# A change to a kernel

A Trainium2 kernel in raw Bass. Each change is traced through the code before it is run; then its result is given, and at the end why.

## The inputs

From the reference program:

~~~python
D_MODEL = 1024
BATCH = 1
SEQ = 1024
DEPTH = 1
EPS = 1e-6
RWKV_HEADS = 8
RWKV_HEAD_DIM = 64
D_RWKV = RWKV_HEADS * RWKV_HEAD_DIM
DECAY_LORA = 64
AAA_LORA = 64
GATE_LORA = 128
LN_X_EPS = 64e-5
MLA_HEADS = 8
QK_NOPE_DIM = 64
QK_ROPE_DIM = 32
QK_HEAD_DIM = QK_NOPE_DIM + QK_ROPE_DIM
V_HEAD_DIM = 64
D_MLA = MLA_HEADS * V_HEAD_DIM
Q_LORA = 256
KV_LORA = 128
ROPE_THETA = 10000.0
Q_BLOCK = 128
RWKV_COLS = 3 * D_RWKV + DECAY_LORA + AAA_LORA + GATE_LORA
MLA_COLS = Q_LORA + KV_LORA + QK_ROPE_DIM
N_BRANCHES = 2
D_IN = RWKV_COLS + MLA_COLS + N_BRANCHES * D_MODEL
D_BRANCH = 512
N_GROUPS = 4
EXPERTS_PER_GROUP = 8
N_EXPERTS = N_GROUPS * EXPERTS_PER_GROUP
TOP_K = 2
D_EXPERT = 256
kernel_name = "hybrid_rwkv7_mla_hmoe_adaln_block"
~~~

The reference program's inputs, by name, type and shape:

~~~text
x: float32 [1, 1024, 1024]
c: float32 [1, 1024]
positions: int32 [1, 1024]
w_ada: float32 [1, 1024, 6144]
b_ada: float32 [1, 6144]
g_norm_mix: float32 [1, 1024]
w_in: float32 [1, 1024, 4256]
mu_shift: float32 [1, 1792]
w0: float32 [1, 512]
w_decay_up: float32 [1, 64, 512]
a0: float32 [1, 512]
w_a_up: float32 [1, 64, 512]
w_g_up: float32 [1, 128, 512]
k_k: float32 [1, 512]
k_a: float32 [1, 512]
r_k: float32 [1, 8, 64]
ln_x_w: float32 [1, 512]
ln_x_b: float32 [1, 512]
g_q_a: float32 [1, 256]
w_uq: float32 [1, 256, 768]
g_kv_a: float32 [1, 128]
w_ukv: float32 [1, 128, 1024]
q_norm: float32 [1, 96]
k_norm: float32 [1, 96]
w_branch: float32 [1, 2, 512, 1024]
w_out: float32 [1, 1024, 1024]
g_norm_ffn: float32 [1, 1024]
w_router_group: float32 [1, 1024, 4]
b_router_group: float32 [1, 4]
w_router_expert: float32 [1, 1024, 32]
b_router_expert: float32 [1, 32]
w_e_gate: float32 [1, 32, 1024, 256]
w_e_up: float32 [1, 32, 1024, 256]
w_e_down: float32 [1, 32, 256, 1024]
~~~

## The kernel

This version passes the check below. Parts that the changes do not touch are left out, as marked.

~~~python
import math
from contextlib import ExitStack, contextmanager
import numpy as np
import concourse.bass as bass
from concourse import mybir
P = 128
D = 1024
SEQ = 1024
KD = D // P
NT = SEQ // P
EPS = 1e-6
HEADS = 8
N = 64
D_RWKV = HEADS * N
CT = D_RWKV // P
# ... lines 16 to 22 left out
NE, NG, EPG, FE = 32, 4, 8, 256
B = 3
NW = 3
NBLK = 48
SURE = 2 * SEQ // P
CHUNK = 64
LEVELS = [2, 4, 8, 16, 32]
DECAY = -math.exp(-0.5)
f32r = mybir.dt.float32r
f32 = mybir.dt.float32
i32 = mybir.dt.int32
u32 = mybir.dt.uint32
ALU = mybir.AluOpType
ACT = mybir.ActivationFunctionType
# ... lines 37 to 43 stand in the diff
    _at += _w
NCONST = _at
# ... lines 46 to 60 stand in the diff
    put("ones", 1.0)
    put("keep", np.broadcast_to(t % CHUNK != 0, (P, P)))
    put("freq", (10000.0 ** (-(np.arange(0, ROPE, 2) / ROPE)))[None, :])
    put("iota", np.arange(NBLK + 1)[None, :])
    put("id64", s % N == t[:, :N])
    put("thr", (np.arange(8) * P)[None, :])
    return c
PCOL = {}
_at = 0
for _name, _w in (("mu", RT), ("w0", CT), ("a0", CT), ("k_k", CT), ("k_a", CT), ("r_k", CT), ("ln_w", CT), ("ln_b", CT)):
    PCOL[_name] = (_at, _at + _w)
    _at += _w
NPCOL = _at
def lay_out(inputs):
    a = {n: np.asarray(v) for n, v in inputs.items()}
    o = dict(a)
    cols = [a[n].reshape(-1, P).T for n in
            ("mu_shift", "w0", "a0", "k_k", "k_a", "r_k", "ln_x_w", "ln_x_b")]
    o["pcol"] = np.concatenate(cols, 1)
# ... lines 80 to 86 left out
    o["w_router"] = np.concatenate([a["w_router_group"][0], a["w_router_expert"][0]], 1)\
        .reshape(KD, P, NG + NE).transpose(1, 0, 2)
    o["b_router"] = np.concatenate([a["b_router_group"], a["b_router_expert"]], 1)
    o["qk_gain"] = np.concatenate([a["q_norm"], a["k_norm"]], 1)
# ... lines 91 to 112 left out
def build(nc, x, c, w_ada, b_ada, g_norm_mix, g_norm_ffn, w_decay_up, w_a_up, w_g_up, g_q_a, w_uq, g_kv_a,
# ... lines 114 to 124 left out
    with ctx:
        def sb(st, name, shape, dt=f32):
            return st.enter_context(nc.sbuf_tensor(name, shape, dt))
# ... lines 128 to 152 left out
        ps = ctx.enter_context(nc.psum_tensor("ps", [P, 8, 512], f32))
        cst = sb(ctx, "cst", [P, NCONST])
# ... lines 155 to 159 left out
        YTM = sb(ctx, "YTM", [P, CT, SEQ])
# ... lines 161 to 170 left out
        def C(name):
            a, b = CONST[name]
            return cst[:, a:b]
# ... lines 174 to 179 left out
        class Rows:
# ... lines 181 to 195 left out
            def replicate(self, eng):
                eng.tensor_copy(self.crep[:], csig[:].unsqueeze(2).broadcast_to([P, KD, P])).then_inc(self.rep_s, 1)
# ... lines 198 to 217 left out
        with phase() as st:
# ... lines 219 to 226 left out
            with nc.Block() as block:
                @block.sync
                def _(sp):
# ... lines 230 to 232 left out
                    for dst, src in ((brow, b_ada[:, 0:2 * D]), (gmix, g_norm_mix)):
                        sp.dma_start(dst[:], src.broadcast_to(list(dst.shape))).then_inc(b_in, 16)
# ... lines 235 to 271 left out
        with phase() as st:
            hh = sb(st, "hh", [P, KD, SEQ], f32r)
# ... lines 274 to 292 left out
            with nc.Block() as block:
# ... lines 294 to 321 left out
                def _(act):
# ... lines 323 to 337 left out
                    for t in range(NT):
# ... lines 339 to 341 left out
                        for g in range(2):
                            act.wait_ge(tr, 2 * t + g + 1)
                            ks = slice(4 * g, 4 * g + 4)
# ... lines 345 to 423 left out
                def _(pe):
# ... lines 425 to 435 left out
                    for t in range(NT):
# ... lines 437 to 439 left out
                        for g in range(2):
# ... lines 441 to 444 left out
                            m.then_inc(tr, 1)
# ... lines 446 to 449 left out
                    def column_tile(b):
                        for n in range(2):
                            at = slice(n * 512, (n + 1) * 512)
# ... lines 453 to 473 left out
        with phase() as st:
# ... lines 475 to 482 left out
            with nc.Block() as block:
# ... lines 484 to 536 left out
                def _(pe):
                    pe.wait_ge(up_in, 32)
                    pe.wait_ge(low, 2)
                    for c_ in range(CT):
                        for j, (w, src, done) in enumerate(((wup[0:64], Z(WA)[0:64], dec),
# ... lines 542 to 544 left out
                            for n in range(2):
                                m = nc.tensor.matmul(ps[:, 2 * j + n], w[:, c_ * P:(c_ + 1) * P],
                                                     src[:, n * 512:(n + 1) * 512], start=True, stop=True)
                            m.then_inc(up_mm, 1)
                    for c_ in range(CT):
# ... lines 550 to 554 left out
                        for n in range(2):
                            m = nc.tensor.matmul(ps[:, 6 + n], C("heads"), sq[:, c_ % 2, n * 512:(n + 1) * 512],
                                                 start=True, stop=True)
                        m.then_inc(ss_mm, 1)
                    pe.wait_ge(dec, CT)
                    pe.wait_ge(a_done, CT)
                    rows2.products(pe, 0, CH * KD)
        yrow = YTM[:].rearrange("p c (t n) -> p (c t) n", n=D_RWKV)
        with phase() as st:
            cum = sb(st, "cum", [P, CT, P])
            ex = sb(st, "ex", [P, 4, CT, P])
            nr = sb(st, "nr", [P, CT, 2, P])
            bd = sb(st, "bd", [P, CT, P])
            kd = sb(st, "kd", [P, CT, P])
# ... lines 569 to 583 stand in the diff
            def tok_rows(i, h):
# ... lines 585 to 593 stand in the diff
            NL = len(LEVELS)
# ... lines 595 to 603 stand in the diff
                    def prepare(z, zseq):
                        nc.gpsimd.tensor_copy(vst[:], z(V0)[:, :, zseq]).then_inc(sm["vst"], 1)
                        nc.gpsimd.tensor_tensor(rk[:], z(R0)[:, :, zseq], z(K0)[:, :, zseq], ALU.mult)\
                          .then_inc(sm["pmul"], 1)
                    def ahead(i):
                        n = SEQ + 1
                        return zT[:].rearrange("p a n -> p (a n)")[:, i * n + P:(i + CT) * n + P]\
                            .rearrange("p (a n) -> p a n", n=n)
                    prepare(lambda i: zT[:, i:i + CT], slice(1, P + 1))
                    with pool.Fori(0, NT) as j:
                        def wait(name, n):
                            pool.wait_ge(sm[name], j * PER[name] + n)
                        seq = bass.ds(j * P, P)
                        zseq = bass.ds(j * P + 1, P)
                        pool.wait_ge(over, j + 1)
                        wait("ex", 1)
                        nc.gpsimd.tensor_tensor(ce[:, 0], aa[:, :, seq], ex[:, 3], ALU.mult).then_inc(sm["pmul"], 1)
                        nc.gpsimd.tensor_tensor(ce[:, 1], zT[:, K0:K0 + CT, zseq], ex[:, 3], ALU.mult)\
                          .then_inc(sm["pmul"], 1)
                        wait("ex", 2)
                        for ch in range(2):
                            end = ex[:, 0, :, (ch + 1) * CHUNK - 1:(ch + 1) * CHUNK]
                            nc.gpsimd.tensor_tensor(dg[:, ch], C("id64").unsqueeze(1).broadcast_to([P, CT, N]),
# ... lines 627 to 647 stand in the diff
                        prepare(ahead, zseq)
                @block.scalar
                def _(act):
                    def exponentials():
                        nc.scalar.activation(ex[:, 2:4], ex[:, 2:4], ACT.Exp).then_inc(sm["ex"], 1)
                        nc.scalar.activation(ex[:, 0], cum[:], ACT.Exp).then_inc(sm["ex"], 1)
                        nc.scalar.activation(ex[:, 1], cum[:], ACT.Exp, scale=-1.0).then_inc(sm["ex"], 1)
                    act.wait_ge(sm["pre"], 2)
                    exponentials()
                    with act.Fori(0, NT) as j:
                        def wait(name, n):
                            act.wait_ge(sm[name], j * PER[name] + n)
                        wait("tr", 4)
                        nc.scalar.activation(tok[:].rearrange("p a c n -> p (a c n)"),
                                             ps[:, 1:4].rearrange("p a n -> p (a n)"), ACT.Copy).then_inc(sm["tok"], 1)
                        nc.scalar.activation(nb[:, :, 0], ps[:, 0].rearrange("p (h n) -> p h n", n=N), ACT.Copy)\
                           .then_inc(sm["nb"], 1)
                        wait("bv", 1)
                        nc.scalar.activation(nb[:, :, 1], ps[:, 6].rearrange("p (h n) -> p h n", n=N), ACT.Copy)\
                           .then_inc(sm["bv_ev"], 1)
# ... lines 668 to 680 stand in the diff
                                exponentials()
                        for c_ in range(2):
# ... lines 683 to 693 stand in the diff
                    lw_next = lw_pad[:, P:].rearrange("p (c n) -> p c n", c=CT)
                    def scans(lw_, seq):
                        for c_ in range(CT):
                            nc.vector.tensor_tensor_scan(cum[:, c_], C("keep"),
                                                         lw_[:, c_, seq], 0.0, ALU.mult, ALU.add)\
                              .then_inc(sm["cum"], 1)
                    def exponents(before):
                        nc.vector.tensor_tensor(ex[:, 2], cum[:], before, ALU.subtract).then_inc(sm["pre"], 1)
                        end = chunks(cum[:])[:, :, CHUNK - 1:CHUNK]
                        nc.vector.tensor_tensor(chunks(ex[:, 3]), end.broadcast_to([P, 2 * CT, CHUNK]),
                                                chunks(cum[:]), ALU.subtract).then_inc(sm["pre"], 1)
                    scans(lw, slice(0, P))
                    dve.wait_ge(sm["cum"], CT)
                    exponents(lw[:, :, 0:P])
                    with dve.Fori(0, NT) as j:
                        def wait(name, n):
                            dve.wait_ge(sm[name], j * PER[name] + n)
                        seq = bass.ds(j * P, P)
                        zseq = bass.ds(j * P + 1, P)
                        wait("ex", 1)
                        nc.vector.scalar_tensor_tensor(nr[:, :, 0], kk[:, :, seq], -1.0, ex[:, 2], ALU.mult, ALU.mult)\
                          .then_inc(sm["mul"], 1)
                        wait("ex", 2)
                        nc.vector.tensor_tensor(nr[:, :, 1], zT[:, R0:R0 + CT, zseq], ex[:, 0], ALU.mult)\
                          .then_inc(sm["mul"], 1)
                        wait("ex", 3)
# ... lines 720 to 734 stand in the diff
                        scans(lw_next, seq)
                        wait("cum", PER["cum"] + CT)
                        exponents(lw_next[:, :, seq])
# ... lines 738 to 771 stand in the diff
                            pe.wait_ge(sm[name], j * PER[name] + n)
                        def four_transposes(bank, src):
                            for c_ in range(CT):
                                m = nc.tensor.transpose(ps[:, bank, c_ * P:(c_ + 1) * P], src[:, c_], C("ident"))
                            m.then_inc(sm["tr"], 1)
                        wait("vst", 1)
                        four_transposes(3, vst)
                        wait("pmul", 1)
                        for c_ in range(CT):
                            m = nc.tensor.matmul(ps[:, 4, c_ * P:(c_ + 1) * P], headrk[:, c_], rk[:, c_],
                                                 start=True, stop=True)
                        m.then_inc(sm["bon"], 1)
                        wait("mul", 1)
                        four_transposes(0, nr[:, :, 0])
                        wait("pmul", 3)
# ... lines 787 to 815 stand in the diff
                                    wait("t0_ev", g + 1)
                                else:
# ... lines 818 to 881 stand in the diff
                        wait("st_ev", 2)
                        pe.sem_inc(over, 1)
        kst.close()
        with phase() as st:
            wg = sb(st, "wg", [P, D_RWKV])
            yc = sb(st, "yc", [P, NT, D_RWKV])
            sq = sb(st, "sq4", [P, 2, D_RWKV])
            mean = sb(st, "mean", [P, NT * HEADS])
            var = sb(st, "var", [P, NT * HEADS])
            part = sb(st, "part", [P, 2, CT, P])
            yT = sb(st, "yT", [P, CT, SEQ])
            gffn = sb(st, "gffn", [1, D])
            rows4 = Rows(st, 4 * D, 4)
            wg_in, cent, sq_s, var_s, root, yn, tr, gm, aff, fin, y_out, dch = sems(
                st, "wg_in", "cent", "sq_s", "var_s", "root4", "yn", "tr4", "gm4", "aff", "fin4", "y_out4", "dch4")
            def by_head(ap):
                return ap.rearrange("p (h n) -> p h n", n=N)
            with nc.Block() as block:
# ... lines 900 to 909 left out
                def _(dve):
                    link = Chain(dve, dch)
                    for t in range(NT):
                        hs = slice(t * HEADS, (t + 1) * HEADS)
# ... lines 914 to 926 left out
                    nc.vector.tensor_scalar(var[:], var[:], 1.0 / N, LN_EPS, ALU.mult, ALU.add).then_inc(var_s, 1)
                    dve.wait_ge(root, 1)
                    link(nc.vector.reciprocal(var[:], var[:]))
                    for t in range(NT + 2):
                        if t < NT:
                            hs = slice(t * HEADS, (t + 1) * HEADS)
# ... lines 933 to 954 left out
                def _(act):
# ... lines 956 to 962 left out
                    for t in range(NT):
                        act.wait_ge(tr, t + 1)
# ... lines 965 to 970 left out
                def _(pe):
# ... lines 972 to 974 left out
                    for t in range(NT):
# ... lines 976 to 982 left out
                        m.then_inc(tr, 1)
# ... lines 984 to 990 left out
        with ExitStack() as st5:
            qkT = sb(st5, "qkT", [P, QK, SEQ])
            vv = sb(st5, "vv", [P, NT, HEADS, N])
            with phase() as st:
# ... lines 995 to 1019 left out
                with nc.Block() as block:
                    @block.sync
                    def _(sp):
                        sp.dma_start(zm[:].rearrange("p t n -> p (t n)"), zm_dram).then_inc(m_in, 16)
                        sp.dma_start(posi[:], pos).then_inc(m_in, 16)
                        sp.dma_start(g_row[:].rearrange("p a n -> p (a n)"),
                                     qk_gain.broadcast_to([P, 2 * QKD])).then_inc(m_in, 16)
                        sp.dma_start(g_lat[:, 0:Q_LORA], g_q_a.broadcast_to([P, Q_LORA])).then_inc(m_in, 16)
                        sp.dma_start(g_lat[:, Q_LORA:], g_kv_a.broadcast_to([P, KV_LORA])).then_inc(m_in, 16)
# ... lines 1029 to 1032 left out
                        for a_ in range(free.shape[0]):
                            sp.dma_start(free[a_], zrow[:].unsqueeze(1).broadcast_to([P, 8, D])).then_inc(z_out, 16)
                        sp.wait_ge(z_out, 16 * free.shape[0])
                    @block.gpsimd
                    def _(pool):
# ... lines 1038 to 1044 left out
                        def rope_keys(t):
                            if t >= QB:
                                pool.wait_ge(trq, 4 * (t - QB + 1))
                            nc.gpsimd.tensor_copy(
                                qk[:, t % QB, HEADS:, N:QKD],
                                zm[:, t, Q_LORA + KV_LORA:].unsqueeze(1).broadcast_to([P, HEADS, ROPE])).then_inc(pe_ev, 1)
# ... lines 1051 to 1113 left out
                    def _(dve):
# ... lines 1115 to 1122 left out
                        for i, shift in enumerate((0.0, 0.25)):
# ... lines 1124 to 1127 left out
                            src = ang[:]
                            for part_ in two_pi_parts():
                                link(nc.vector.scalar_tensor_tensor(trig[:, i], turns[:], -part_, src,
                                                                    ALU.mult, ALU.add))
                                src = trig[:, i]
# ... lines 1133 to 1241 left out
            with phase() as st:
# ... lines 1243 to 1254 left out
                with nc.Block() as block:
                    @block.tensor
                    def _(pe):
                        def scores(n):
# ... lines 1259 to 1261 left out
                            bank = 2 * (n % 2)
# ... lines 1263 to 1267 left out
                            at = (i % 4) * P
                            o = ps[:, bank + i // 4, at:at + P]
                            nc.tensor.matmul(o, q, kT_[:, i * P:(i + 1) * P], start=True, stop=False)
                            nc.tensor.matmul(o, C("ident"), C("causal"), start=False, stop=True).then_inc(s_mm, 1)
# ... lines 1272 to 1310 left out
                    def _(act):
                        for n, (h, i) in enumerate(items):
# ... lines 1313 to 1315 left out
                            bank = 2 * (n % 2)
# ... lines 1317 to 1326 left out
                    def _(dve):
                        def peak(n):
                            h, i = items[n]
                            dve.wait_ge(s_mm, n + 1)
                            bank = 2 * (n % 2)
# ... lines 1332 to 1364 left out
        with phase() as st:
            M = alias("M", [P, 2, KD, SEQ])
            G = sb(st, "G", [P, 2, KD, SEQ])
            hs = alias("hs", [P, 2, KD, SEQ])
# ... lines 1369 to 1373 left out
            hh, hl = hs[:, 0], hs[:, 1]
# ... lines 1375 to 1378 left out
            PIECE = 2
# ... lines 1380 to 1392 left out
            with nc.Block() as block:
                @block.sync
                def _(sp):
                    def gate_weights(i, br):
                        src = w_gates[bass.ds(i + br * KD, 1)].rearrange("a p k n -> (a p) (k n)")
                        sp.dma_start(wraw[:, br], src).then_inc(w_in[br], 16)
                    def branch_weights(i, b):
                        src = w_br[bass.ds(i, 1)].rearrange("a p b k n -> (a p) (b k n)")
                        sp.dma_start(wraw[:, b], src).then_inc(w_in[b], 16)
                    gate_weights(0, 0)
                    for j in range(KD // PIECE):
                        rows = slice(PIECE * j, PIECE * (j + 1))
# ... lines 1405 to 1424 left out
                def _(pe):
                    def gate_tile(i, br, first):
# ... lines 1427 to 1429 left out
                        for k in range(KD):
# ... lines 1431 to 1433 left out
                            for n in range(2):
                                at = slice(n * 512, (n + 1) * 512)
# ... lines 1436 to 1443 left out
                    def branch_tile(i, b, first):
                        pe.wait_ge(w_lo, 2 * i + (b + 1 + N_GATES))
                        for br, mov in enumerate(((yh, yl), (vh, v_lo7))):
# ... lines 1447 to 1452 left out
                            for n in range(2):
                                at = slice(n * 512, (n + 1) * 512)
# ... lines 1455 to 1465 left out
                    for t in range(NT):
                        if t >= 4:
                            pe.wait_ge(o_ev, t - 3)
                        rows = slice(t * P, (t + 1) * P)
                        for k in range(KD):
# ... lines 1471 to 1473 left out
                            for n in range(2):
                                at = slice(n * 512, (n + 1) * 512)
# ... lines 1476 to 1479 left out
                def _(act):
# ... lines 1481 to 1484 left out
                    for j in range(KD // PIECE):
                        rows = slice(PIECE * j, PIECE * (j + 1))
# ... lines 1487 to 1505 left out
                    def merged(i):
                        act.wait_ge(m_add, i + 1)
                        src, dst = (g[:, bass.ds(i, 1)].rearrange("p a n -> p (a n)") for g in (G[:, 0], mh))
# ... lines 1509 to 1524 left out
                def _(dve):
# ... lines 1526 to 1529 left out
                    for j in range(KD // PIECE):
                        rows = slice(PIECE * j, PIECE * (j + 1))
# ... lines 1532 to 1584 left out
        with phase() as st:
# ... lines 1586 to 1601 left out
            both = sb(st, "both", [P, NT, NE])
# ... lines 1603 to 1614 left out
            with nc.Block() as block:
# ... lines 1616 to 1664 left out
                def _(dve):
# ... lines 1666 to 1688 left out
                    G, E = lg[:, :, 0:NG], lg[:, :, NG:]
# ... lines 1690 to 1774 left out
                    nc.tensor.matmul(ps[:, 6, 0:NT * NE], C("before"), sel, start=True, stop=True)
# ... lines 1776 to 1842 left out
                                last = nc.tensor.transpose(ps[:, g, j * P:(j + 1) * P], rows[:, 4 * g + j], C("ident"))
# ... lines 1844 to 1850 left out
                            last = nc.tensor.transpose(ps[:, 4, k * P:(k + 1) * P], hrows[:, k], C("ident"))
# ... lines 1852 to 1963 left out
            rows = sb(st, "rows", [P, 2 * NT, D])
# ... lines 1965 to 2009 left out
~~~

## The check

Each version is built for the chip and then run in the instruction-level simulator with its race detector on. The run must end, and the outputs must be finite and agree with the reference within bounds. A version can fail by a data race, a semaphore race, a deadlock, NaN or inf, wrong values, a read of memory that it has not written, or a refusal by the build. The simulator fills memory that was never written with NaN and refuses most reads of bytes that still belong to an earlier tile.

## Change 1, to the kernel above

~~~diff
--- before.py
+++ after.py
@@ -37,7 +37,7 @@
 AX = mybir.AxisListType
 CONST = {}
 _at = 0
-for _name, _w in (("ident", P), ("mask4", 4 * P), ("up1", P), ("offt", len(LEVELS) * P), ("causal", P),
+for _name, _w in (("ident", P), ("mask4", 4 * CHUNK), ("up1", CHUNK), ("offt", len(LEVELS) * CHUNK), ("causal", P),
                   ("heads", P), ("before", P), ("ones", P), ("keep", P), ("freq", 16), ("iota", NBLK + 1),
                   ("thr", 8), ("id64", N)):
     CONST[_name] = (_at, _at + _w)
@@ -46,15 +46,14 @@
 def const_table():
     c = np.zeros((P, NCONST), np.float32)
     s, t = np.arange(P)[:, None], np.arange(P)[None, :]
-    same = s // CHUNK == t // CHUNK
     def put(name, v):
         a, b = CONST[name]
         c[:, a:b] = v
     put("ident", s == t)
-    before, upto = (s < t) & same, (s <= t) & same
-    put("mask4", np.concatenate([before, upto, before, upto], 1))
-    put("up1", (s // 2 == t // 2) & (s < t))
-    put("offt", np.concatenate([(s // (2 * b) == t // (2 * b)) & (s // b < t // b) for b in LEVELS], 1))
+    sc, tc = s % CHUNK, t[:, :CHUNK]
+    put("mask4", np.concatenate([sc < tc, sc <= tc, sc < tc, sc <= tc], 1))
+    put("up1", (sc // 2 == tc // 2) & (sc < tc))
+    put("offt", np.concatenate([(sc // (2 * b) == tc // (2 * b)) & (sc // b < tc // b) for b in LEVELS], 1))
     put("causal", np.where(t <= s, 0.0, -1e30))
     put("heads", s // N == t // N)
     put("before", s < t)
@@ -569,15 +568,15 @@
             ce = sb(st, "ce", [P, 2, CT, P])
             tok = sb(st, "tok", [P, 3, CT, P])
             nb = sb(st, "nb", [P, HEADS, 2, N])
-            mats = sb(st, "mats", [P, HEADS, 4, P])
-            off = sb(st, "off", [P, 2, 4, P])
-            xx = ce[:].rearrange("p a c n -> p (a c) n")
-            tt = sb(st, "tt", [P, HEADS, 2, P])
+            mats = sb(st, "mats", [P, HEADS, 4, CHUNK])
+            off = sb(st, "off", [P, 2, 4, CHUNK])
+            xx = ce[:, 0].rearrange("p c (h n) -> p (c h) n", n=CHUNK)
+            tt = sb(st, "tt", [P, HEADS, 2, CHUNK])
             wu = sb(st, "wu", [P, HEADS, 2, N])
             pt = sb(st, "pt", [P, CT, P])
-            mt = sb(st, "mt", [P, 2, CT, P])
+            mt = sb(st, "mt", [P, 2, CT, N])
             rk = sb(st, "rk", [P, CT, P])
-            S = sb(st, "S", [P, 2, CT, P])
+            S = sb(st, "S", [P, 2, CT, N])
             headrk = zT[:, WA, 0:CT * P].rearrange("p (c n) -> p c n", c=CT)
             dg = zT[:, WA, 512:1024].rearrange("p (h c n) -> p h c n", c=CT, h=2)
             vst = sb(st, "vst", [P, CT, P])
@@ -585,9 +584,9 @@
                 return tok[:, i, h // 2, 64 * (h % 2):64 * (h % 2) + 64]
             def v_rows(h):
                 return tok_rows(2, h)
-            PER = dict(cum=4, pre=2, ex=3, vst=1, mul=4, pmul=3, tr=4, tok=1, nb=1, pair=8, pair_ev=8, t0=4, t0_mm=2,
+            PER = dict(cum=4, pre=2, ex=3, vst=1, mul=4, pmul=3, tr=4, tok=1, nb=1, pair=4, pair_ev=4, t0=4, t0_mm=2,
                        t0_ev=2, off=10, x=10, x_ev=10, t=10, t_ev=10, bv=1, bv_ev=1, wu=2, wu_ev=2, pt=1, pt_ev=1,
-                       mr=1, mt_ev=2, dg=2, st=2, st_ev=2, y=1, y_ev=1, bon=1, bon_ev=1)
+                       mr=1, mt_ev=1, dg=2, st=2, st_ev=2, y=1, y_ev=1, bon=1, bon_ev=1)
             sm = {n: sem(st, "r_" + n) for n in PER}
             init = sem(st, "r_init")
             over = sem(st, "r_over")
@@ -595,9 +594,15 @@
             assert PER["off"] == 2 * NL
             def head(h):
                 return h // 2, slice(64 * (h % 2), 64 * (h % 2) + 64)
+            def chunks_first(ap):
+                return ap.rearrange("p c (h n) -> p h c n", n=CHUNK)
             def chunks(ap):
                 return ap.rearrange("p c (h n) -> p (c h) n", n=CHUNK)
             XB, DB = (0, 3), (1, 4)
+            PAIR = ((5, 6), (7, 4))
+            YB = (3, 6)
+            CHROWS = (slice(0, CHUNK), slice(CHUNK, P))
+            by_parity = mats[:].rearrange("p (c two) k n -> p two c (k n)", two=2)
             with nc.Block() as block:
                 @block.gpsimd
                 def _(pool):
@@ -627,21 +632,22 @@
                                                     end.broadcast_to([P, CT, N]), ALU.mult).then_inc(sm["dg"], 1)
                         for g in range(2):
                             hs = slice(4 * g, 4 * g + 4)
-                            wait("pair_ev", 4 * g + 4)
+                            wait("pair_ev", 2 * g + 2)
                             nc.gpsimd.tensor_tensor(tt[:, hs, 1], mats[:, hs, 0],
-                                                    C("up1").unsqueeze(1).broadcast_to([P, 4, P]), ALU.mult)\
+                                                    C("up1").unsqueeze(1).broadcast_to([P, 4, CHUNK]), ALU.mult)\
                               .then_inc(sm["t0"], 1)
                             wait("t0", 2 * g + 1)
                             nc.gpsimd.tensor_tensor(tt[:, hs, 1], tt[:, hs, 1],
-                                                    C("ident").unsqueeze(1).broadcast_to([P, 4, P]), ALU.add)\
+                                                    C("id64").unsqueeze(1).broadcast_to([P, 4, CHUNK]), ALU.add)\
                               .then_inc(sm["t0"], 1)
                         for l in range(NL):
-                            a = CONST["offt"][0] + l * P
+                            a = CONST["offt"][0] + l * CHUNK
                             for g in range(2):
                                 if l:
                                     wait("x", 2 * (l - 1) + g + 1)
                                 nc.gpsimd.tensor_tensor(off[:, g], mats[:, 4 * g:4 * g + 4, 0],
-                                                        cst[:, a:a + P].unsqueeze(1).broadcast_to([P, 4, P]), ALU.mult)\
+                                                        cst[:, a:a + CHUNK].unsqueeze(1)
+                                                        .broadcast_to([P, 4, CHUNK]), ALU.mult)\
                                   .then_inc(sm["off"], 1)
                         wait("tr", 1)
                         wait("bon_ev", 1)
@@ -668,13 +674,15 @@
                         for g in range(2):
                             wait("t0_mm", g + 1)
                             nc.scalar.activation(tt[:, 4 * g:4 * g + 4, 0],
-                                                 ps[:, XB[g]].rearrange("p (h n) -> p h n", n=P), ACT.Copy)\
+                                                 ps[:, XB[g], 0:4 * CHUNK].rearrange("p (h n) -> p h n", n=CHUNK),
+                                                 ACT.Copy)\
                                .then_inc(sm["t0_ev"], 1)
                         for l in range(NL):
                             for g in range(2):
                                 wait("x", 2 * l + g + 1)
                                 nc.scalar.activation(xx[:, 4 * g:4 * g + 4],
-                                                     ps[:, XB[g]].rearrange("p (h n) -> p h n", n=P), ACT.Copy)\
+                                                     ps[:, XB[g], 0:4 * CHUNK].rearrange("p (h n) -> p h n", n=CHUNK),
+                                                     ACT.Copy)\
                                    .then_inc(sm["x_ev"], 1)
                             if l == 0:
                                 wait("pre", PER["pre"] + 2)
@@ -683,11 +691,11 @@
                             wait("st", c_ + 1)
                             if c_ == 1:
                                 wait("y", 1)
-                            nc.scalar.activation(S[:, 1 - c_].rearrange("p c n -> p (c n)"), ps[:, 4 + c_], ACT.Copy).then_inc(sm["st_ev"], 1)
+                            nc.scalar.activation(S[:, 1 - c_].rearrange("p c n -> p (c n)"), ps[:, 4 + c_, 0:CT * N],
+                                                 ACT.Copy).then_inc(sm["st_ev"], 1)
                 @block.vector
                 def _(dve):
                     nc.vector.memset(S[:], 0.0).then_inc(init, 1)
-                    nc.vector.memset(mt[:], 0.0).then_inc(init, 1)
                     for c_ in range(CT):
                         nc.vector.tensor_scalar(headrk[:, c_], C("heads"), PC("r_k", c_), None, ALU.mult)\
                           .then_inc(init, 1)
@@ -720,15 +728,18 @@
                         nc.vector.tensor_tensor(bd[:], aa[:, :, seq], ex[:, 1], ALU.mult).then_inc(sm["mul"], 1)
                         nc.vector.tensor_tensor(kd[:], zT[:, K0:K0 + CT, zseq], ex[:, 1], ALU.mult)\
                           .then_inc(sm["mul"], 1)
-                        for h in range(HEADS):
-                            wait("pair", h + 1)
-                            nc.vector.tensor_tensor(mats[:, h].rearrange("p a n -> p (a n)"), ps[:, 5 + h % 3],
-                                                    C("mask4"), ALU.mult).then_inc(sm["pair_ev"], 1)
                         wait("bon", 1)
                         wait("vst", 1)
                         nc.vector.tensor_tensor(zT[:, V0:V0 + CT, zseq], vst[:],
                                                 ps[:, 4].rearrange("p (c n) -> p c n", c=CT), ALU.mult)\
                           .then_inc(sm["bon_ev"], 1)
+                        for g in range(2):
+                            for hp in range(2):
+                                wait("pair", 2 * g + hp + 1)
+                                nc.vector.tensor_tensor(by_parity[:, hp, 2 * g:2 * g + 2],
+                                                        ps[:, PAIR[g][hp]].rearrange("p (c m) -> p c m", c=2),
+                                                        C("mask4").unsqueeze(1).broadcast_to([P, 2, 4 * CHUNK]),
+                                                        ALU.mult).then_inc(sm["pair_ev"], 1)
                         wait("mul", 4)
                         wait("pmul", 3)
                         wait("dg", 2)
@@ -738,34 +749,29 @@
                         for l in range(NL):
                             for g in range(2):
                                 wait("t", 2 * l + g + 1)
-                                hs = slice(4 * g, 4 * g + 4)
-                                nc.vector.tensor_tensor(tt[:, hs].rearrange("p h a n -> p (h a n)"),
-                                                        tt[:, hs].rearrange("p h a n -> p (h a n)"),
-                                                        ps[:, DB[g]:DB[g] + 2].rearrange("p a n -> p (a n)"), ALU.add)\
-                                  .then_inc(sm["t_ev"], 1)
+                                ks = slice(0, 2) if l < NL - 1 else slice(1, 2)
+                                now = tt[:, 4 * g:4 * g + 4, ks]
+                                add = ps[:, DB[g]].rearrange("p (h a n) -> p h a n", h=4, a=2)[:, :, ks]
+                                nc.vector.tensor_tensor(now, now, add, ALU.add).then_inc(sm["t_ev"], 1)
                         for g in range(2):
                             wait("wu", g + 1)
                             nc.vector.tensor_copy(wu[:, 4 * g:4 * g + 4].rearrange("p h a n -> p (h a n)"),
                                                   ps[:, XB[g]]).then_inc(sm["wu_ev"], 1)
                         wait("dg", 2)
                         wait("mr", 1)
-                        for i in range(2):
-                            half = slice(64 * i, 64 * i + 64)
-                            for ch in range(2):
-                                m = nc.vector.tensor_tensor(
-                                    mt[half, ch, :, half],
-                                    ps[half, 1 + ch].rearrange("p (c n) -> p c n", c=CT)[:, :, half],
-                                    dg[half, ch], ALU.add)
-                            m.then_inc(sm["mt_ev"], 1)
+                        nc.vector.tensor_tensor(mt[:].rearrange("p a c n -> p a (c n)"), ps[:, 1:3, 0:CT * N],
+                                                dg.rearrange("p a c n -> p a (c n)"), ALU.add).then_inc(sm["mt_ev"], 1)
                         wait("pt", 1)
-                        nc.vector.tensor_tensor(pt[:], ps[:, 7].rearrange("p (c n) -> p c n", c=CT), nr[:, :, 1],
-                                                ALU.add).then_inc(sm["pt_ev"], 1)
+                        nc.vector.tensor_tensor(chunks_first(pt[:]),
+                                                ps[:, 0:8:7, 0:CT * CHUNK].rearrange("p a (c n) -> p a c n", c=CT),
+                                                chunks_first(nr[:, :, 1]), ALU.add).then_inc(sm["pt_ev"], 1)
                         wait("y", 1)
-                        nc.vector.tensor_copy(yrow[:, bass.ds(j, 1)].rearrange("p a n -> p (a n)"), ps[:, 6])\
+                        nc.vector.tensor_copy(yrow[:, bass.ds(j, 1)].rearrange("p a (c h n) -> p (a h) c n", c=CT, n=N),
+                                              ps[:, 3:7:3, 0:CT * N].rearrange("p h (c n) -> p h c n", c=CT))\
                           .then_inc(sm["y_ev"], 1)
                 @block.tensor
                 def _(pe):
-                    pe.wait_ge(init, 2 + CT)
+                    pe.wait_ge(init, 1 + CT)
                     pe.sem_inc(over, 1)
                     with pe.Fori(0, NT) as j:
                         def wait(name, n):
@@ -787,29 +793,36 @@
                         four_transposes(1, ce[:, 0])
                         four_transposes(2, ce[:, 1])
                         wait("mul", 4)
+                        for c_ in range(CT):
+                            g = c_ // 2
+                            if c_ == 2:
+                                wait("bon_ev", 1)
+                            for i, src in enumerate((bd, kd)):
+                                for hp in range(2):
+                                    half = slice(64 * hp, 64 * hp + 64)
+                                    for rows in CHROWS:
+                                        at = (c_ % 2) * 4 * CHUNK + i * 2 * CHUNK
+                                        m = nc.tensor.matmul(
+                                            ps[rows, PAIR[g][hp], at:at + 2 * CHUNK]
+                                            .rearrange("p (a n) -> p a n", a=2),
+                                            src[half, c_, rows], nr[half, c_, :, rows], start=True, stop=True)
+                                    if c_ % 2 and i:
+                                        m.then_inc(sm["pair"], 1)
+                        wait("tok", 1)
+                        wait("pair_ev", 4)
                         for h in range(HEADS):
-                            c_, half = head(h)
-                            if h >= 3:
-                                wait("pair_ev", h - 2)
-                            bank = ps[:, 5 + h % 3]
-                            both = nr[half, c_].rearrange("p a n -> p (a n)")
-                            nc.tensor.matmul(bank[:, 0:2 * P], bd[half, c_], both, start=True, stop=True)
-                            nc.tensor.matmul(bank[:, 2 * P:4 * P], kd[half, c_], both, start=True, stop=True)\
-                              .then_inc(sm["pair"], 1)
-                        wait("tok", 1)
-                        wait("pair_ev", HEADS)
-                        for h in range(HEADS):
-                            m = nc.tensor.matmul(ps[:, 6, h * N:(h + 1) * N], mats[:, h, 2], v_rows(h),
-                                                 start=True, stop=True)
+                            for rows in CHROWS:
+                                m = nc.tensor.matmul(ps[rows, 6, h * N:(h + 1) * N], mats[rows, h, 2], v_rows(h)[rows],
+                                                     start=True, stop=True)
                         m.then_inc(sm["bv"], 1)
                         wait("nb", 1)
                         for g in range(2):
                             wait("t0", 2 * g + 2)
                             for h in range(4):
-                                m = nc.tensor.transpose(ps[:, XB[g], h * P:(h + 1) * P], tt[:, 4 * g + h, 1],
-                                                        C("ident"))
+                                for rows in CHROWS:
+                                    m = nc.tensor.matmul(ps[rows, XB[g], h * CHUNK:(h + 1) * CHUNK],
+                                                         tt[rows, 4 * g + h, 1], C("id64")[rows], start=True, stop=True)
                             m.then_inc(sm["t0_mm"], 1)
-                        wait("bon_ev", 1)
                         for l in range(NL):
                             for g in range(2):
                                 if l == 0:
@@ -818,64 +831,87 @@
                                     wait("t_ev", 2 * (l - 1) + g + 1)
                                 wait("off", 2 * l + g + 1)
                                 for h in range(4):
-                                    m = nc.tensor.matmul(ps[:, XB[g], h * P:(h + 1) * P], off[:, g, h],
-                                                         tt[:, 4 * g + h, 0], start=True, stop=True)
+                                    for rows in CHROWS:
+                                        m = nc.tensor.matmul(ps[rows, XB[g], h * CHUNK:(h + 1) * CHUNK],
+                                                             off[rows, g, h], tt[rows, 4 * g + h, 0],
+                                                             start=True, stop=True)
                                 m.then_inc(sm["x"], 1)
                             for g in range(2):
                                 wait("x_ev", 2 * l + g + 1)
                                 for h in range(4):
-                                    o = ps[:, DB[g] + h // 2, (h % 2) * 2 * P:(h % 2) * 2 * P + 2 * P]
+                                    o = ps[:, DB[g], h * 2 * CHUNK:(h + 1) * 2 * CHUNK]
                                     hh = 4 * g + h
-                                    nc.tensor.matmul(o[:, 0:P], tt[:, hh, 1], xx[:, hh], start=True, stop=True)
-                                    m = nc.tensor.matmul(o[:, P:2 * P], xx[:, hh], tt[:, hh, 1], start=True, stop=True)
+                                    if l < NL - 1:
+                                        for rows in CHROWS:
+                                            nc.tensor.matmul(o[rows, 0:CHUNK], tt[rows, hh, 1], xx[rows, hh],
+                                                             start=True, stop=True)
+                                    for rows in CHROWS:
+                                        m = nc.tensor.matmul(o[rows, CHUNK:], xx[rows, hh], tt[rows, hh, 1],
+                                                             start=True, stop=True)
                                 m.then_inc(sm["t"], 1)
                         wait("bv_ev", 1)
                         for g in range(2):
                             wait("t_ev", 2 * (NL - 1) + g + 1)
                             for h in range(4):
-                                m = nc.tensor.matmul(ps[:, XB[g], h * P:(h + 1) * P], tt[:, 4 * g + h, 1],
-                                                     nb[:, 4 * g + h].rearrange("p a n -> p (a n)"),
-                                                     start=True, stop=True)
+                                for rows in CHROWS:
+                                    m = nc.tensor.matmul(ps[rows, XB[g], h * P:(h + 1) * P], tt[rows, 4 * g + h, 1],
+                                                         nb[rows, 4 * g + h].rearrange("p a n -> p (a n)"),
+                                                         start=True, stop=True)
                             m.then_inc(sm["wu"], 1)
                         wait("wu_ev", 2)
                         for h in range(HEADS):
-                            o = ps[:, 6, h * N:(h + 1) * N]
-                            nc.tensor.matmul(o, mats[:, h, 1], wu[:, h, 1], start=(h == 0), stop=False,
-                                             skip_group_check=True)
-                            nc.tensor.matmul(o, mats[:, h, 3], v_rows(h), start=False, stop=False,
-                                             skip_group_check=True)
-                        for ch in range(2):
-                            rows = slice(64 * ch, 64 * ch + 64)
-                            for h in range(HEADS):
-                                c_, half = head(h)
-                                at = slice(c_ * P + 64 * (h % 2), c_ * P + 64 * (h % 2) + 64)
-                                nc.tensor.matmul(ps[half, 1 + ch, at], wu[rows, h, 0], tok_rows(0, h)[rows],
-                                                 start=True, stop=True)
-                                nc.tensor.matmul(ps[half, 4 + ch, at], tok_rows(0, h)[rows], wu[rows, h, 1],
-                                                 start=(h < 2), stop=False, skip_group_check=True)
-                                m = nc.tensor.matmul(ps[half, 4 + ch, at], tok_rows(1, h)[rows], v_rows(h)[rows],
-                                                     start=False, stop=False, skip_group_check=True)
+                            c_, half = head(h)
+                            at = slice(c_ * N, (c_ + 1) * N)
+                            for rows in CHROWS:
+                                nc.tensor.matmul(ps[rows, YB[h % 2], at], mats[rows, h, 1], wu[rows, h, 1],
+                                                 start=(c_ == 0), stop=False, skip_group_check=True)
+                            for rows in CHROWS:
+                                nc.tensor.matmul(ps[rows, YB[h % 2], at], mats[rows, h, 3], v_rows(h)[rows],
+                                                 start=False, stop=False, skip_group_check=True)
+                        for c_ in range(CT):
+                            at = slice(c_ * N, (c_ + 1) * N)
+                            for ch, rows in enumerate(CHROWS):
+                                for h in (2 * c_, 2 * c_ + 1):
+                                    half = head(h)[1]
+                                    nc.tensor.matmul(ps[half, 1 + ch, at], wu[rows, h, 0], tok_rows(0, h)[rows],
+                                                     start=True, stop=True)
+                            for ch, rows in enumerate(CHROWS):
+                                for h in (2 * c_, 2 * c_ + 1):
+                                    half = head(h)[1]
+                                    nc.tensor.matmul(ps[half, 4 + ch, at], tok_rows(0, h)[rows], wu[rows, h, 1],
+                                                     start=(c_ == 0), stop=False, skip_group_check=True)
+                            for ch, rows in enumerate(CHROWS):
+                                for h in (2 * c_, 2 * c_ + 1):
+                                    half = head(h)[1]
+                                    m = nc.tensor.matmul(ps[half, 4 + ch, at], tok_rows(1, h)[rows], v_rows(h)[rows],
+                                                         start=False, stop=False, skip_group_check=True)
                         m.then_inc(sm["mr"], 1)
-                        for h in range(HEADS):
-                            c_, half = head(h)
-                            m = nc.tensor.matmul(ps[half, 7, c_ * P:(c_ + 1) * P], wu[:, h, 0], mats[:, h, 1],
-                                                 start=True, stop=True)
+                        for c_ in range(CT):
+                            for ch, rows in enumerate(CHROWS):
+                                for h in (2 * c_, 2 * c_ + 1):
+                                    half = head(h)[1]
+                                    m = nc.tensor.matmul(ps[half, 7 * ch, c_ * CHUNK:(c_ + 1) * CHUNK], wu[rows, h, 0],
+                                                         mats[rows, h, 1], start=True, stop=True)
                         m.then_inc(sm["pt"], 1)
                         wait("mt_ev", 2)
                         pe.wait_ge(over, j + 1)
                         for ch in range(2):
                             if ch == 1:
                                 wait("st_ev", 1)
-                            for c_ in range(CT):
-                                m = nc.tensor.matmul(ps[:, 4 + ch, c_ * P:(c_ + 1) * P], mt[:, ch, c_], S[:, ch, c_],
-                                                     start=False, stop=(c_ == CT - 1), skip_group_check=True)
+                            for h in range(HEADS):
+                                c_, half = head(h)
+                                m = nc.tensor.matmul(ps[half, 4 + ch, c_ * N:(c_ + 1) * N], mt[half, ch, c_],
+                                                     S[half, ch, c_], start=False, stop=(c_ == CT - 1),
+                                                     skip_group_check=True)
                             m.then_inc(sm["st"], 1)
                             if ch == 0:
                                 wait("pt_ev", 1)
-                            rows = slice(64 * ch, 64 * ch + 64)
-                            for c_ in range(CT):
-                                m = nc.tensor.matmul(ps[rows, 6, c_ * P:(c_ + 1) * P], pt[:, c_, rows], S[:, ch, c_],
-                                                     start=False, stop=(c_ == CT - 1), skip_group_check=True)
+                            rows = CHROWS[ch]
+                            for h in range(HEADS):
+                                c_, half = head(h)
+                                m = nc.tensor.matmul(ps[rows, YB[h % 2], c_ * N:(c_ + 1) * N], pt[half, c_, rows],
+                                                     S[half, ch, c_], start=False, stop=(c_ == CT - 1),
+                                                     skip_group_check=True)
                             if ch == 1:
                                 m.then_inc(sm["y"], 1)
                         wait("y_ev", 1)
~~~

### Trace

1. Hunks in order.
- Constants: `mask4`, `up1`, `offt` shrink to CHUNK=64 columns, indexed by `s % CHUNK`.
- Buffers: `mats`, `off`, `tt`, `mt`, `S` narrow to 64; `xx` now aliases `ce[:, 0]` only.
- `PER`: `pair` and `pair_ev` 8→4, `mt_ev` 2→1.
- New names: `PAIR=((5,6),(7,4))`, `YB=(3,6)`, `CHROWS`, `by_parity`, `chunks_first`.
- GpSimd: `wait("pair_ev", 2*g+2)`, `id64` for `ident`, narrower masks.
- ScalarE: copies read 256 columns of banks `XB[g]` and `4+c_`.
- VectorE: `memset(mt)` removed; the `bon_ev` product moves ahead of four pair evacuations; the `t_ev` add reads bank `DB[g]` only; one `mt` add with one `mt_ev` increment; `pt` reads banks 0 and 7; `yrow` reads banks 3 and 6.
- TensorE: `init` wait 1+CT; matmuls split by `CHROWS`; `wait("bon_ev", 1)` moves to `c_ == 2`; y goes to `YB`, pt to bank `7*ch`; `wait("mt_ev", 2)` stays as unchanged context.

2. Is `init` met? VectorE increments once for `memset(S)` and CT=4 times for `headrk`, total 5; `pe.wait_ge(init, 1 + CT)` asks 5. Without the memset, `mt` is written whole ([P,2,256]) by the new add before its matmul reads.

3. Counts of `pair`. `m.then_inc(sm["pair"], 1)` sits in the `hp` loop under `c_ % 2 and i`: c_=1,i=1 gives 1 (hp 0) and 2 (hp 1); c_=3 gives 3 and 4. Total 4 matches PER. Increment 1 rides on the last write to bank 5 (columns 384:512, rows 64:128); the Trainium skill, "TensorE: Matmul & The Clock Gate", states matmuls start and end in program order, so earlier bank 5 writes are done. VectorE then reads bank 5 while TensorE writes bank 6, a different bank. Each bank gets columns 0:128, 128:256, 256:384, 384:512 on both row halves, so all 512 columns read are written.

4. Bank 4 reuse: it holds the `bon` product, read by the `bon_ev` instruction, and now also `PAIR[1][1]`. TensorE does `wait("bon_ev", 1)` at c_=2 before writing it. Could that cycle? `bon_ev` needs `bon` and `vst`, both earlier on their engines, and it now precedes `wait("pair", ...)` on VectorE, so no cycle forms. Bank 7 was last read for `pt_ev` in the previous trip, which TensorE waits on. Banks 5 and 6 are covered by `wait("st_ev", 2)` and `wait("y_ev", 1)`.

5. `pair_ev`: four increments per trip. `by_parity[:, hp, 2g:2g+2]` covers heads 2c+hp for c=2g,2g+1; g=0 gives heads 0..3 after two increments. GpSimd waits 2 then 4 for `hs` 0:4 and 4:8, which agrees. TensorE's `wait("pair_ev", 4)` precedes its `bv` writes to bank 6 and its later level writes to bank 4.

6. Row tiles into one bank. The Trainium skill, "PSUM — Partial Sum Buffer", warns that writes from different row tiles into one bank and quadrant collide. Pair matmuls: row tile follows `hp`, and so does the bank. In `bv`, `t0_mm`, `x`, `t`, `wu`, row tile 0 writes partitions 0:64 and row tile 64 writes 64:128, disjoint quadrants. For `mr` and `pt`, the row tile is `ch` and the bank follows `ch`. The final y matmuls use row tile `half` with bank `YB[h % 2]`, following parity. The state matmuls use row tile `half` onto partitions `half` of bank `4+ch`, where earlier `mr` writes came from row tile `ch`; the `mt_ev` wait lies between, and it depends on `mr`.

7. `xx` over `ce[:, 0]`: shape [P, 8, 64]. ScalarE writes it after `wait("x", ...)`, downstream of `wait("tok", 1)` on TensorE, which follows `wait("tr", 4)` and so the transposes of `ce`. The next trip's GpSimd write to `ce` waits on `over`.

8. Last level, l=4: TensorE skips `o[rows, 0:CHUNK]`, and VectorE uses `ks = slice(1, 2)`, so the skipped columns are not read. Only `tt[..., 1]` feeds the `wu` matmuls. The `t` and `t_ev` counts stay 10.

9. Banks 3 and 0 after `wu`: y writes bank 3 and pt writes bank 0 after `wait("wu_ev", 2)`, which ends VectorE's reads of `XB`. y uses `start=(c_ == 0)` for h=0 and h=1 on both row halves, and no other `start=True` touches banks 3 or 6 before `y`. The next trip's `four_transposes(3, vst)` follows `wait("y_ev", 1)`. Bank 1 is rewritten by `mr` after both last `t_ev` waits.

10. Count of `mt_ev`. The old VectorE code incremented it twice per trip, once per `i`, with PER 2. The new code has one instruction, `nc.vector.tensor_tensor(mt[:]...).then_inc(sm["mt_ev"], 1)`, and `PER` has `mt_ev=1`. TensorE's line after `m.then_inc(sm["pt"], 1)` is still `wait("mt_ev", 2)`, which is `pe.wait_ge(sm[name], j * PER[name] + n)`. At j=0 it asks 0·1+2 = 2; trip 0 delivers 1. Can VectorE's trip 1 supply the second increment? After its `mt` add, VectorE passes `wait("pt", 1)` (TensorE incremented `pt` just before stalling), increments `pt_ev`, and reaches `wait("y", 1)`. `m.then_inc(sm["y"], 1)` stands in TensorE's `ch == 1` branch, after the `mt_ev` wait. VectorE cannot leave trip 0 until TensorE passes, and TensorE cannot pass until VectorE reaches trip 1's add. The pattern would be the same at j=4 (needs 6, has 5) and j=7 (needs 9, the total ever is 8). No other engine's printed lines increment `mt_ev`, and the old code's two increments account fully for the old PER. The loop stalls in trip 0.

11. Other engines at that point: ScalarE sits at `wait("st", 1)`, GpSimd at `pool.wait_ge(over, j + 1)` for j=1, needing 2 while `over` is 1. None can advance.

12. Operand legality. New matmuls pair operands that start on the same partition (`src[half]` with `nr[half]`, `tt[rows]` with `C("id64")[rows]`), outputs start at partition 0 or 64 and stay in one bank. The new VectorE instructions take one PSUM input each, with at most three free dimensions, and GpSimd reads only SBUF. The `yrow` rearrange merges a size-1 `a` with `h`, giving [P,2,4,64] against the same PSUM shape. SBUF use falls.

13. Weighing. Steps 2 to 9 and 12 close on printed lines, so nothing before the stall shows a race, an unwritten read or a refusal; the stepped bank views `0:8:7` and `3:7:3` leave a small chance of a refusal at build. The `mt_ev` mismatch holds on every schedule in the first trip. The run is expected to deadlock with TensorE at `wait("mt_ev", 2)` and VectorE at `wait("y", 1)`.

Verdict before the run: it deadlocks (chance of passing: 2 in 100).

### Result

The version deadlocked.

~~~text
DeadlockException: Deadlock detected!
simulate(): machine quiescent with 6 timeline(s) still parked — deadlock:
  Core 0: PE waits for DVE, DVE waits for PE.
  The program has branches, so an instruction said to be still to come may never run.
  Core 0: PE is stuck at I-2246 (EventSemaphore, just before kernel.py:903): r_mt_ev (Sem210) is 1 and must be >= 2. DVE I-1712 (TensorTensor, kernel.py:762) adds 1 on each pass of its loop, and DVE is stuck in that loop at I-8666.
  Core 0: DVE is stuck at I-8666 (FusedRegOps, just before kernel.py:769): r_y (Sem214) is 0 and must be >= 1. PE I-2280 (Matmult, kernel.py:912) would add 1, but comes 32 instructions after I-2246, where PE is stuck.
  Core 0: PL is stuck at I-8644 (FusedRegOps, just before kernel.py:625): r_over (Sem219) is 1 and must be >= 2. PE I-2283 (EventSemaphore, just after kernel.py:912) would add 1, but comes 33 instructions after I-2246, where PE is stuck.
  Core 0: ACT is stuck at I-1533 (Activation, kernel.py:694): r_st (Sem212) is 0 and must be >= 1. PE I-2254 (Matmult, kernel.py:903) would add 1, but comes 8 instructions after I-2246, where PE is stuck; 1 more instruction would add to it.
  Core 0: SP is stuck at I-2297 (EventSemaphore): barrier_Pool_Activation_PE_DVE_SP_release (Sem97) is 0 and must be >= 1. PL I-2300 (EventSemaphore, just before kernel.py:150) would add 4, but comes 44 instructions after I-8644, where PL is stuck; 15 more instructions would add to it.
~~~

## Trying a fix

Step 10 already finds this fault: `r_mt_ev` is 1 and PE, at I-2246, asks for at least 2. DVE I-1712 adds 1 per pass, but DVE is held at I-8666 by `r_y`, whose increment PE I-2280 comes 32 instructions after the stall.

~~~diff
--- before.py
+++ after.py
@@ -894,5 +894,5 @@
                                                          mats[rows, h, 1], start=True, stop=True)
                         m.then_inc(sm["pt"], 1)
-                        wait("mt_ev", 2)
+                        wait("mt_ev", 1)
                         pe.wait_ge(over, j + 1)
                         for ch in range(2):
~~~

The wait becomes `j + 1`, which trip j's single `mt` add supplies; that add writes both chunks and itself waits for `mr` and `dg`, so the state matmuls stay ordered behind the `mt` they read. `PER` already has 1. The new risk is what the stall hid: the per-head state and y matmuls, the stepped bank view `3:7:3` and numerics over eight trips. Their counts and bank hand-overs agree in the printed lines, so passing is likely. Chance of passing: 90 in 100.

The patched version passed the check.

The run confirms that `wait("mt_ev", 1)` ends the stall and that the state matmuls, final y matmuls and `yrow` copy behind it agree with the reference within bounds; the patched version was not run on a chip. The patch cures the fault: it asks for the one increment that each trip delivers, gives up no overlap and keeps every other line of the change. The printed code shows no other place to mend.

## Why change 1 failed

The rule comes from the code's `wait`, which asks for `j * PER[name] + n`: that total may not exceed what the code before the loop, the earlier trips and trip j can have delivered by the time the wait must pass. The printed `wait("cum", PER["cum"] + CT)` may ask for more than one trip's count because `scans` also runs before the loop; `mt_ev` has no such increment in the printed lines. Before the change, the loop over `i` incremented `mt_ev` twice per trip and `PER` held `mt_ev=2`, so the same line was met.

A chip would hang too: the cycle holds on every schedule, and the Trainium skill, "Debugging Trainium Hangs", lists unsatisfiable semaphore waits as a cause of hangs.

The trace in hindsight. Step 10 decided it, and its count at j=0 holds. The message confirms both stuck waits, and the positions that step 11 gives for ScalarE and GpSimd.

The doubt in step 13 about `0:8:7` and `3:7:3` is settled for the build already by the failing version, which was built and ran. The state matmuls and final y matmuls of step 6 and the `yrow` copy of step 12 lay past the stall there; the patched version ran them and passed.

To carry over. When a change merges instructions that increment a semaphore and lowers its per-trip count, find every wait on that semaphore, unchanged context lines included, and compare the first trip's demand with the increments that can now arrive before that wait must pass, those made before the loop included.
